# A change to a kernel

A Trainium2 kernel in raw Bass. Each change is traced through the code before it is run; then its result is given, and at the end why.

## The inputs

From the reference program:

~~~python
D_MODEL = 1024
BATCH = 1
SEQ = 512
DEPTH = 1
GRID_W = 64
CTX_LEN = 256
MLA_HEADS = 8
QK_NOPE = 64
QK_ROPE = 32
QK_DIM = QK_NOPE + QK_ROPE
V_DIM = 64
Q_LORA = 384
KV_LORA = 256
ROPE_THETA = 10000.0
Q_BLOCK = 128
F_GROUPS = 4
F_GROUP_DIM = 128
D_F = F_GROUPS * F_GROUP_DIM
OFF_Q = 0
OFF_KV = OFF_Q + Q_LORA
OFF_KPE = OFF_KV + KV_LORA
OFF_F = OFF_KPE + QK_ROPE
OFF_GA = OFF_F + D_F
OFF_GB = OFF_GA + D_MODEL
N_IN = OFF_GB + D_MODEL
N_EXPERTS = 16
D_EXPERT = 512
CAPACITY_FACTOR = 2
EPS = 1e-6
LRU_HEADS = 16
LRU_HEAD_DIM = 64
D_LRU = LRU_HEADS * LRU_HEAD_DIM
SC_GROUPS = 8
SC_GROUP_DIM = 64
D_SC = SC_GROUPS * SC_GROUP_DIM
D_MIX = D_LRU + D_SC
D_IN = 2 * D_LRU + 3 * D_SC
LRU_CONV_WIDTH = 4
SC_CONV_WIDTH = 3
RG_C = 8.0
D_FF = 3 * D_MODEL
FFN_CONV_WIDTH = 3
_drawn_inputs = setup_inputs
def setup_inputs(seed=0):
    out = dict(first_inputs(seed))
    for name, value in second_inputs(seed + 1).items():
        if name != "x":
            out[name + "_2"] = value
    return out
def setup_inputs(seed=0):
    import zlib
    import numpy as np
    out = dict(_drawn_inputs(seed))
    spreads = {}
    factors = {'ctx': 5.746,
     'c_ctx': 4.001,
     'b_mod': 3.425,
     'norm1_g': 8.0,
     'q_a_norm_g': 8.0,
     'kv_a_norm_g': 8.0,
     'w_q_up': 3.367,
     'q_norm_g': 8.0,
     'k_norm_g': 8.0,
     'norm2_g': 7.982,
     'norm1_g_2': 3.651,
     'lru_ba_2': 64.0,
     'lru_bx_2': 64.0,
     'norm2_g_2': 22.408,
     'final_g_2': 7.484,
     'lru_conv_b_2': 8.0}
    for name, (base, spread) in spreads.items():
        noise = np.random.default_rng([zlib.crc32(name.encode()), seed]).standard_normal(out[name].shape)
        drawn = base * np.exp(spread * noise) if base else spread * noise
        out[name] = __import__('jax').numpy.asarray(drawn.astype(out[name].dtype))
    for name, factor in factors.items():
        out[name] = (out[name] * factor).astype(out[name].dtype)
    return out
~~~

## The kernel

This version passes the check below. Parts that the changes do not touch are left out, as marked.

~~~python
import concourse.bass as bass
from concourse import mybir
from contextlib import ExitStack
F32 = mybir.dt.float32
F32R = mybir.dt.float32r
I32 = mybir.dt.int32
U32 = mybir.dt.uint32
ALU = mybir.AluOpType
ACT = mybir.ActivationFunctionType
AX = mybir.AxisListType
P = 128
T = 512
TC = 256
TK = T + TC
D = 1024
KD = D // P
EPS = 1e-6
H = 8
QK = 96
NOPE = 64
ROPE = 32
VD = 64
QL = 384 // P
KL = 256 // P
NF = 512 // P
TT = T // P
KT = TK // P
# ... lines 28 to 37 left out
CH = 2048
NRAW = 4
NHL = 3
NEX = 15
EX_CHUNKS = 12
SECTIONS = [("s1", 19, True), ("mod_b", 16, False), ("wo", 2, True), ("w_out", 4, True),
            ("w_in_2", 14, True), ("w_out_2", 6, True), ("ffn", 36, True)]
B = 128
S1_QKV, S1_KPE, S1_F, S1_DFT = 0, 44 * B, 46 * B, 80 * B
# ... lines 47 to 49 left out
HH = H // 2
# ... lines 51 to 57 left out
def q_block(half, k):
    i = half * QL + k
    return S1_Q + i // 5 * CH + i % 5 * QW
# ... lines 61 to 67 stand in the diff
    _n += _w
NCOLS = _n
class Order:
    def __init__(self):
        self.at = {}
    def add(self, *name):
        assert name not in self.at, name
        self.at[name] = len(self.at)
# ... lines 76 to 82 left out
        self.bank, self.freed, self.prev = [], [], []
# ... lines 84 to 92 left out
    def add(self, *name, by="dve", raw=(), split=(), bank=None):
        t = len(self.tiles)
        self.tiles.add(*name)
        b = self.banks[(t - self.start) % self.nb] if bank is None else bank
        self.bank.append(b)
        if isinstance(by, str):
            self.counts[by] += 1
            by = (by, self.counts[by])
        self.freed.append(by)
        self.prev.append(self.owner.get(b))
        self.owner[b] = t
        for c in raw:
            self.last_user["raw", c] = t
        for c in split:
            self.last_user["split", c] = t
    def freed_count(self, t):
        return self.freed[t][1]
def section_start(name, split_only):
    n = 0
    for s, k, split in SECTIONS:
# ... lines 113 to 119 left out
    def add(split):
        nonlocal ns, nr
        out.append((split, ns if split else nr))
        ns, nr = ns + split, nr + (not split)
    for name, k, split in SECTIONS:
# ... lines 125 to 132 left out
CHUNKS = raw_chunks()
RAW_OF_RAW = [n for n, (s, _) in enumerate(CHUNKS) if not s]
RAW_OF_SPLIT = [n for n, (s, _) in enumerate(CHUNKS) if s]
SPLIT0 = {s: section_start(s, True) for s, _, sp in SECTIONS if sp}
# ... lines 137 to 146 left out
def blocks(base, first, count, width=B):
    return range(base + first // CH, base + (first + count * width - 1) // CH + 1)
def split_steps():
    o = Order()
    for j in range(KD):
# ... lines 152 to 165 stand in the diff
            o.add("f_ch", g, 1)
# ... lines 167 to 189 left out
            o.add("ff", q, i)
# ... lines 191 to 198 stand in the diff
X_BANKS = (3, 4, 0, 1, 6, 0, 1, 6)
# ... lines 200 to 206 left out
def make_plan():
    p = Plan()
    s1 = SPLIT0["s1"]
# ... lines 210 to 216 left out
    p.add("ssqc_rows", by="act", bank=6)
# ... lines 218 to 245 stand in the diff
    for half in range(2):
# ... lines 247 to 257 left out
    def four_o(j, bank=None):
# ... lines 259 to 304 left out
    for t, half in X_TOK[2:4]:
        p.add("x_tok", t, half, by="act")
    p.add("aff_t", bank=7)
    for t, half in X_TOK[4:]:
# ... lines 309 to 334 left out
        for half in range(2):
# ... lines 336 to 372 left out
PLAN = make_plan()
TILE = PLAN.tiles
# ... lines 375 to 387 left out
SPLIT_DUE = [split_due(c) for c in range(NSPLIT)]
# ... lines 389 to 395 stand in the diff
            return nc.alloc_sbuf_tensor_at(name, shape, dt, offset=base + int(kb * 1024))
        def sem(name):
            return ctx.enter_context(nc.semaphore(name))
        raw = at("raw", 0, [P, NRAW, CH])
        w_hi = at("w_hi", 32, [P, NHL, CH], F32R)
        w_lo = at("w_lo", 56, [P, NHL, CH], F32R)
        ex_ring = at("ex_ring", 0, [P, NEX - 1, CH])
        R = 80
        x1 = at("x1", R + 96, [P, KD, T])
        cols = at("cols", R + 122.75, [P, NCOLS])
        mod = at("mod", R + 124.25, [P, 48, 2])
        ones = at("ones", R + 124.75, [P, P])
        ident = at("ident", R + 125.25, [P, P])
# ... lines 409 to 412 left out
        def part(off, n):
            return small[:, off:off + n]
        a1, a1c, a2 = part(0, 8), part(8, 8), part(16, 8)
        eps, csil = part(24, 1), part(32, 16)
        nc8, c8 = part(64, 8), part(72, 8)
        sp_z, sp_s, sp_s2, sp_p = part(80, 8), part(88, 8), part(96, 8), part(104, 8)
# ... lines 419 to 424 stand in the diff
        hc_lo = at("hc_lo", R + 40, [P, KD, TC], F32R)
# ... lines 426 to 430 left out
        mod_in = [at(f"mod_in{i}", R + kb, [P, KD, 2 * P]) for i, kb in enumerate((0, 16, 8, 24, 32, 40, 72, 80))]
        sum_x = at("sum_x", R + 106, [P, T])
# ... lines 433 to 440 stand in the diff
        cq_lo = at("cq_lo", R + 86, [P, QL, T], F32R)
        ckv_hi = at("ckv_hi", R + 92, [P, KL, TK], F32R)
        ckv_lo = at("ckv_lo", R + 98, [P, KL, TK], F32R)
        f_hi = at("f_hi", R + 32, [P, NF, T], F32R)
        f_lo = at("f_lo", R + 40, [P, NF, T], F32R)
        fc_hi = at("fc_hi", R + 48, [P, 2, 2, 2, 256], F32R)
# ... lines 447 to 462 stand in the diff
        sqs_q = at("sqs_q", R + 64, [P, 2, QW])
        q_sw = at("q_sw", R + 67, [P, HH, 2, 2, 8])
        q_tok = [at("q_tok0", R + 114, [P, TT, HH, QK]), at("q_tok1", R + 80, [P, TT, HH, QK])]
        sqs_k = at("sqs_k", R + 108, [P, 2, T])
        ks_v = at("ks_v", R + 120, [P, KT, H])
        ks_t = at("ks_t", R + 120.25, [P, KT, H])
        k_tok = [at(f"k_tok{t}", R + kb, [P, H, QK]) for t, kb in enumerate((104, 107, 110, 28, 12, 15))]
        r_q = at("r_q", R + 122, [P, 2, TT, HH])
        r_k = at("r_k", R + 122.125, [P, KT, H])
        qk_y = at("qk_y", R + 122.3125, [P, KT * H])
# ... lines 473 to 550 left out
        psum = nc.alloc_psum_tensor("psum", [P, 8, T], F32)
# ... lines 552 to 558 left out
        w_lo_done = sem("w_lo_done")
# ... lines 560 to 563 left out
        freed_act = sem("freed_act")
        freed_dve = sem("freed_dve")
        hi_done = sem("hi_done")
        lo_done = sem("lo_done")
        cols_in = sem("cols_in")
        consts_in = sem("consts_in")
        ident_in = sem("ident_in")
        cpad_zero = sem("cpad_zero")
# ... lines 572 to 577 stand in the diff
        x_again = sem("x_again")
        wab_in = sem("wab_in")
        silu_done = sem("silu_done")
        sq_done = sem("sq_done")
# ... lines 582 to 585 left out
        pre_done = sem("pre_done")
        act_seq = sem("act_seq")
        dve_seq = sem("dve_seq")
        ones_done = sem("ones_done")
        kr_done = sem("kr_done")
# ... lines 591 to 602 left out
        rcol_done = sem("rcol_done")
# ... lines 604 to 648 left out
        def col(name, j=0, n=1):
# ... lines 650 to 655 stand in the diff
        def _(sp):
            sp.dma_start(cols[:], cols_d).then_inc(cols_in, 16)
            def load(n, slot):
                sp.dma_start(raw[:, slot, :], stream[n, :, :]).then_inc(raw_full[slot], 16)
            for i in range(4):
                sp.dma_start(x0[:, 2 * i:2 * i + 2, :], x_d[:, 2 * i:2 * i + 2, :]).then_inc(x_in[i], 16)
            sp.dma_start(ident[:], ident_d).then_inc(ident_in, 16)
# ... lines 663 to 672 left out
            sp.wait_ge(tile_full, TILE["ssqx_rows"] + 1)
            load_mod(6)
            load_mod(7)
            sp.dma_start(c0[:], ctx_d).then_inc(ctx_in, 16)
            load(3, 3)
# ... lines 678 to 685 stand in the diff
                if split:
                    sp.wait_ge(w_lo_done, k + 1)
                else:
                    sp.wait_ge(macc_done, k + 1)
# ... lines 690 to 698 left out
                    sp.wait_ge(tile_full, LAST["split", LAST_SPLIT - NHL + (i - NRAW) // 2] + 1)
# ... lines 700 to 741 left out
            def lo(c, slot, raw_slot):
                pool.wait_ge(w_hi_done, c + 1)
                if LAST_SPLIT <= c < LAST_SPLIT + NHL:
                    pool.wait_ge(ex_used, last_in(4 + NHL + slot) + 1)
                if c == LAST_SPLIT + 1:
                    pool.wait_ge(lo_done, SPLITS["g", KD - 1] + 1)
                    w = slice(0, CH // 2)
                    nc.gpsimd.tensor_tensor(w_lo[:, slot, w], raw[:, raw_slot, w], w_hi[:, slot, w].bitcast(F32),
                                            ALU.subtract).then_inc(w_lo_half, 1)
                    w = slice(CH // 2, CH)
                    nc.gpsimd.tensor_tensor(w_lo[:, slot, w], raw[:, raw_slot, w], w_hi[:, slot, w].bitcast(F32),
                                            ALU.subtract).then_inc(w_lo_done, 1)
                    return
                nc.gpsimd.tensor_tensor(w_lo[:, slot, :], raw[:, raw_slot, :], w_hi[:, slot, :].bitcast(F32),
                                        ALU.subtract).then_inc(w_lo_done, 1)
# ... lines 757 to 783 left out
        def _(pe):
            mm = nc.tensor.matmul
            seen = [0]
            def open_tile(*name):
                t = TILE[name]
                prev = PLAN.prev[t]
                if prev is not None:
                    pe.wait_ge(freeing[PLAN.freed[prev][0]], PLAN.freed_count(prev))
                return psum[:, PLAN.bank[t], :]
            def weights(base, off, width):
                c, o = base + off // CH, off % CH
                assert o + width <= CH
                if c == 0 and seen[0] == 0 and o + width <= CH // 2:
                    if o == 0:
                        pe.wait_ge(w_lo_first, 1)
                    return w_hi[:, 0, o:o + width], w_lo[:, 0, o:o + width]
                if c == LAST_SPLIT + 1 and o + width <= CH // 2:
                    if o == 0:
                        pe.wait_ge(w_lo_half, 1)
                elif c + 1 > seen[0]:
                    pe.wait_ge(w_lo_done, c + 1)
                    seen[0] = c + 1
                return w_hi[:, c % NHL, o:o + width], w_lo[:, c % NHL, o:o + width]
            def mm3(o, w, x, start, stop):
                mm(o, w[0], x[0], start=start, stop=False)
                mm(o, w[0], x[1], start=False, stop=False)
                return mm(o, w[1], x[0], start=False, stop=stop)
            def done(ins):
                ins.then_inc(tile_full, 1)
            def project(o, base, off, width, ks, x_of):
                for i, k in enumerate(ks):
                    last = mm3(o, weights(base, off + i * width, width), x_of(k), i == 0, i == len(ks) - 1)
                return last
# ... lines 817 to 842 left out
            def columns(o, at, src, tiles, rows=P, start=True, stop=True):
                for t in range(tiles):
                    last = mm(o[:, at + t:at + t + 1], src[:, t * P:(t + 1) * P], one[0:rows, :],
                              start=start and t == 0, stop=stop, skip_group_check=True)
                return last
            def broadcast(o, at, tiles, rows=P):
                for t in range(tiles):
                    last = mm(o[0:rows, t * P:(t + 1) * P], rcol[:, at + t:at + t + 1].to_broadcast([P, rows]), ident[:],
                              start=True, stop=True)
                return last
            rcols = [0]
            def wait_rcol():
                rcols[0] += 1
                pe.wait_ge(rcol_done, rcols[0])
# ... lines 857 to 893 left out
            first = [open_tile("cq", j) for j in range(QL)] + [open_tile("ckv", j) for j in range(KL)]
# ... lines 895 to 898 left out
            for k in range(KD):
                for i in range(QL + KL):
# ... lines 901 to 915 left out
                    if k == 6 and i == QL + KL - 1:
                        o = open_tile("bc_c")
# ... lines 918 to 925 stand in the diff
                for k in ks:
                    pe.wait_ge(lo_done, SPLITS["hc", k] + 1)
# ... lines 928 to 956 stand in the diff
                    pe.wait_ge(lo_done, SPLITS["f", g] + 1)
                    for half in range(2):
                        o = open_tile("f_ch", g, half)
                        for t in range(2):
                            tok = slice((2 * half + t) * P, (2 * half + t + 1) * P)
# ... lines 962 to 974 stand in the diff
                        o = open_tile(name, g - 1)
                        a = slice(part * P, part * P + P)
                        for t in range(TT):
                            x_hi, x_lo = weights(s1, S1_DFT + t * T, T)
# ... lines 979 to 1414 left out
        def _(act):
            A = nc.scalar.activation
# ... lines 1417 to 1428 left out
            def take(*name):
                split_weights(TILE[name])
                full(act, *name)
                return bank(*name)
            def hi(dst, src, **kw):
                A(dst, src, ACT.Identity if "bias" in kw else ACT.Copy, **kw).then_inc(hi_done, 1)
            pres = [0]
            def hi_of_pre(dst, src, **kw):
                pres[0] += 1
                act.wait_ge(pre_done, pres[0])
                hi(dst, src, **kw)
# ... lines 1440 to 1454 left out
            for g in range(4):
                if g == 3:
                    act.wait_ge(ctx_in, 16)
                    A(sq_c0[:], c0[:], ACT.Square).then_inc(sq_done, 1)
                rows_copy(g)
                if g == 0:
                    act.wait_ge(raw_full[0], 16)
                    A(w_hi[:, 0, 0:CH // 2], raw[:, 0, 0:CH // 2], ACT.Copy).then_inc(w_hi_first, 1)
                for j in range(2 * g, 2 * g + 2):
                    h_hi_part(j)
# ... lines 1465 to 1499 stand in the diff
                if g >= 1:
                    A(four_sin[:, g % 2, :], take("four_s", g - 1)[:, 0:FH], ACT.Copy).then_inc(freed_act, 1)
# ... lines 1502 to 1514 left out
            for j in range(KD):
                A(gbf[:, j, :], take("gb", j), ACT.Sigmoid).then_inc(freed_act, 1)
            for j in range(KD // 2):
                split_weights(TILE["four_o", j])
            for t in range(KT):
                o = take("uk", t)
                if t >= 2:
# ... lines 1522 to 1528 stand in the diff
                if part == 0:
                    hi(q_hi[h % 2][0:QK, :], take("qT", h)[0:QK, :], scale=gain("q_gain"))
# ... lines 1531 to 1655 left out
            def lru_gates(j):
                A(lru_a[:, j, :], take("lru_r", j), ACT.Sigmoid, bias=col("lru_ba_2", j)).then_inc(freed_act, 1)
                o = take("lru_i", j)
                for s in range(2):
                    a, b = slice(s * HD, s * HD + HD), slice((1 - s) * HD, (1 - s) * HD + HD)
                    ins = A(lru_b[a, j, :], o[b, :], ACT.Sigmoid, bias=cols[a, COLS["lru_bx_2"] + j:COLS["lru_bx_2"] + j + 1])
                ins.then_inc(lru_i_done, 1)
                act.wait_ge(freed_act, PLAN.freed_count(TILE["lru_r", j]))
                A(lru_v[:, j, :], lru_a[:, j, :], ACT.Tanh, scale=c8[:, j:j + 1]).then_inc(av_done, 1)
# ... lines 1665 to 1671 stand in the diff
# ... lines 1672 to 1732 left out
        def _(dve):
            V = nc.vector
            n = [0]
            def link(ins):
                n[0] += 1
                ins.then_inc(dve_seq, 1)
                dve.wait_ge(dve_seq, n[0])
            def pre_(ins):
                ins.then_inc(pre_done, 1)
            def lo(dst, src, hi_part, *name):
                dve.wait_ge(hi_done, SPLITS[name] + 1)
                return V.tensor_tensor(dst, src, hi_part.bitcast(F32), ALU.subtract)
            def take(*name):
                full(dve, *name)
                return bank(*name)
            def free(ins):
                ins.then_inc(freed_dve, 1)
# ... lines 1750 to 1777 left out
            def inverse_norms(src, n, groups):
                v_, t, y = src[:, 32:32 + n], src[:, 48:48 + n], ny[:, 0:n]
                for a, m, scale in groups:
                    link(V.tensor_scalar(v_[:, a:a + m], src[:, a:a + m], scale, EPS, ALU.mult, ALU.add))
                newton(v_, t, y, rcol[:, 0:n]).then_inc(rcol_done, 1)
# ... lines 1783 to 1791 left out
            def norm(count, mk_pre, mk_lo, first=0):
                for j in range(first, count + 1):
                    if j < count:
                        pre_(mk_pre(j))
                    if j > first:
                        mk_lo(j - 1).then_inc(lo_done, 1)
# ... lines 1798 to 1824 left out
            inverse_norms(take("ssq_cc"), 2, [(0, 2, 1.0 / D)])
# ... lines 1826 to 1883 stand in the diff
                    for half in range(2):
                        o = take("f_ch", g, half)
                        dve.wait_ge(hi_done, SPLITS["f_ch", g, half] + 1)
                        V.tensor_tensor(fc_lo[:, g % 2, half, :, :], o.rearrange("p (t c) -> p t c", t=2),
                                        fc_hi[:, g % 2, half, :, :].bitcast(F32), ALU.subtract).then_inc(lo_done, 1)
                if g >= 1:
                    dve.wait_ge(freed_act, PLAN.freed_count(TILE["four_s", g - 1]))
# ... lines 1891 to 1893 left out
# ... lines 1894 to 1903 stand in the diff
# ... lines 1904 to 1907 left out
                    ins = V.tensor_reduce(v_[:, t * HH:(t + 1) * HH], sqs_q[:, n % 2, :].rearrange("p (h d) -> p h d", h=HH),
# ... lines 1909 to 1917 stand in the diff
                for t in range(TT):
                    o = bank("uq", half, t)[:, 0:QW].rearrange("p (h d) -> p h d", h=HH)
                    o_sw = o[:, :, NOPE:QK].rearrange("p h (a f c) -> p h a f c", a=2, f=2)
                    r = r_q[:, half, t, :].unsqueeze(2)
                    dst = q_tok[half][:, t, :, :]
                    sin = rope_t[:, TT + t, :].rearrange("p (a f c) -> p a f c", a=2, f=2)
                    V.tensor_tensor(dst[:, :, NOPE:QK], o[:, :, NOPE:QK],
                                    rope_t[:, t, :].unsqueeze(1).to_broadcast([P, HH, ROPE]), ALU.mult)
                    for f in range(2):
                        ins = V.tensor_tensor(q_sw[:, :, :, f, :], o_sw[:, :, :, 1 - f, :],
# ... lines 1928 to 1958 left out
            for t in range(KT):
                dve.wait_ge(ksq_done, t + 1)
# ... lines 1961 to 1974 stand in the diff
# ... lines 1975 to 2025 left out
            link(V.scalar_tensor_tensor(out=a2, in0=mod[:, 4 * KD:5 * KD, 0], scalar=1.0, in1=col("norm2_g", 0, KD),
                                        op0=ALU.add, op1=ALU.mult))
# ... lines 2028 to 2143 left out
            V.tensor_tensor(aff_2[:, :, :, 1], aff[:], aff_2[:, :, :, 0].bitcast(F32), ALU.subtract).then_inc(affs_done, 1)
            def pair_rows(i):
                V.tensor_copy(pair_r[:, i % 2, :].rearrange("p (e c) -> p e c", e=2),
                              ident[0:NE, 2 * i:2 * i + 2].unsqueeze(2).to_broadcast([NE, 2, CAP])).then_inc(pair_done, 1)
            pair_rows(0)
# ... lines 2149 to 2155 stand in the diff
            link(V.tensor_tensor(sp_s2, sp_z, sp_z, ALU.mult))
# ... lines 2157 to 2318 left out
def kernel(**inputs):
# ... lines 2320 to 2331 left out
        for off, p in parts:
# ... lines 2333 to 2336 left out
    norm = 1.0 / np.sqrt(T * P)
# ... lines 2338 to 2340 left out
    dftc = np.concatenate([np.cos(angc) * norm, np.sin(angc) * norm], axis=1).astype(f)
    nfreq = ROPE // 4
    inv = (1.0 / (f(10000.0) ** (np.arange(nfreq, dtype=f) / f(nfreq)))).astype(f)
    rope = np.zeros((ROPE, 2, T), f)
    for axis, pos in enumerate((tt // 64, tt % 64)):
        an = (pos.astype(f)[:, None] * inv[None, :]).astype(f)
        an = np.concatenate([an, an], axis=1).T
        rope[axis * 16:axis * 16 + 16, 0] = np.cos(an)
# ... lines 2349 to 2364 stand in the diff
             for q in range(4) for base in (0, D) for k in range(KD)]
    mod = tiles(w_mod)[:, 8 * CH:]
# ... lines 2367 to 2380 left out
    for half in range(2):
        for k in range(QL):
            parts.append((q_block(half, k), wqu[k * P:(k + 1) * P, half * QW:(half + 1) * QW]))
    s1 = pad(parts, 19 * CH)
# ... lines 2385 to 2411 left out
    stream = np.concatenate([(split_part if split else mod)[:, k * CH:(k + 1) * CH] for split, k in CHUNKS] + ex + mod_a, axis=1)
    stream = np.ascontiguousarray(stream.reshape(P, -1, CH).transpose(1, 0, 2))
    assert stream.shape[0] == len(CHUNKS) + PAIRS * EX_CHUNKS + KD, (stream.shape, len(CHUNKS))
    cols = np.zeros((P, NCOLS), f)
# ... lines 2416 to 2422 left out
    cols[:QK, COLS["q_gain"]] = 1.0
# ... lines 2424 to 2430 stand in the diff
    cols[:, COLS["sel"]:COLS["sel"] + NE] = (np.arange(P)[:, None] % 32 == np.arange(NE)[None, :])
    cols[:, COLS["tok"]:COLS["tok"] + 2 * TT] = np.repeat(np.arange(TT) * P, 2)[None, :] + np.arange(P)[:, None]
# ... lines 2433 to 2435 left out
    def chan(x):
# ... lines 2437 to 2443 stand in the diff
    out = nc.dram_tensor("out", (P, TT, D), F32, kind="ExternalOutput").ap()
# ... lines 2445 to 2449 left out
~~~

## The check

Each version is built for the chip and then run in the instruction-level simulator with its race detector on. The run must end, and the outputs must be finite and agree with the reference within bounds. A version can fail by a data race, a semaphore race, a deadlock, NaN or inf, wrong values, a read of memory that it has not written, or a refusal by the build. The simulator fills memory that was never written with NaN and refuses most reads of bytes that still belong to an earlier tile.

## Change 1, to the kernel above

~~~diff
--- before.py
+++ after.py
@@ -61,7 +61,7 @@
 COLS = {}
 _n = 0
 for _name, _w in [("norm1_g", 8), ("b_mod", 48), ("q_a_norm_g", QL), ("kv_a_norm_g", KL), ("q_gain", 1),
-                  ("k_norm_g", 1), ("k_gain", 1), ("norm2_g", 8), ("cond", 16), ("norm1_g_2", 8), ("lru_conv_w_2", 32),
+                  ("k_gain", 1), ("norm2_g", 8), ("cond", 16), ("norm1_g_2", 8), ("lru_conv_w_2", 32),
                   ("lru_conv_b_2", 8), ("lru_ba_2", 8), ("lru_bx_2", 8), ("lru_lambda_2", 8),
                   ("sc_conv_w_2", 12), ("norm2_g_2", 8), ("ffn_conv_w_2", 144), ("final_g_2", 8), ("slot", 1), ("sel", NE), ("tok", 2 * TT)]:
     COLS[_name] = _n
@@ -152,14 +152,14 @@
         o.add("h", j)
     for j in range(KD):
         o.add("hc", j)
-    o.add("f", 0)
-    o.add("f", 1)
     for j in range(QL):
         o.add("cq", j)
     for j in range(KL):
         o.add("ckv", j)
-    o.add("f", 2)
-    o.add("f", 3)
+    for j in range(KL):
+        o.add("ckv_c", j)
+    for g in range(NF):
+        o.add("f", g)
     for g in range(NF + 1):
         if g < NF:
             o.add("f_ch", g, 0)
@@ -191,8 +191,7 @@
     return o
 SPLITS = split_steps()
 RES2 = 2 * KD + PAIRS * KD
-PRE_Q = 2 * KD + QL + KL
-PRE_SC = PRE_Q + KD
+PRE_SC = 3 * KD
 PRE_FF = PRE_SC + SC + LRU
 GATES_AFTER = {3: (0,), 4: (1, 2), 5: (3,), 6: (4,), 7: (5,)}
 GATES_LAST = (6, 7)
@@ -218,28 +217,23 @@
     p.add("ssq_cc", by=("rcol_done", 2), bank=7)
     p.add("bc_c", by=("pre_done", 2 * KD), bank=6)
     for j in range(QL):
-        p.add("cq", j, split=(s1, s1 + 2), bank=j)
+        p.add("cq", j, by=("lo_done", SPLITS["cq", j] + 1), split=(s1, s1 + 2), bank=j)
     for j in range(KL):
-        p.add("ckv", j, split=(s1, s1 + 1), bank=QL + j)
-    p.add("kpe", 0, split=blocks(s1, S1_KPE, 2), bank=5)
-    p.add("ckv_c", split=(s1 + 1,), bank=7)
+        p.add("ckv", j, by=("lo_done", SPLITS["ckv", j] + 1), split=(s1, s1 + 1), bank=QL + j)
+    p.add("kpe", 0, by="act", bank=5)
+    p.add("ckv_c", by=("lo_done", SPLITS["ckv_c", KL - 1] + 1), split=(s1 + 1,), bank=7)
     p.phase(6)
-    p.add("kpe", 1, split=blocks(s1, S1_KPE, 2))
-    p.add("f", 0, by=("lo_done", SPLITS["f", 0] + 1), split=blocks(s1, S1_F, 8))
-    p.add("ssq_c", by=("rcol_done", 3))
-    p.add("f", 1, by=("lo_done", SPLITS["f", 1] + 1), split=blocks(s1, S1_F + 8 * B, 8))
-    p.add("bc_cq", by=("pre_done", 2 * KD + QL))
-    p.add("bc_ckv", 0, by=("pre_done", PRE_Q))
-    p.add("bc_ckv", 1, by=("pre_done", PRE_Q))
-    p.add("rot_k")
-    p.add("f", 2, by=("lo_done", SPLITS["f", 2] + 1), split=blocks(s1, S1_F + 16 * B, 8))
-    p.add("f", 3, by=("lo_done", SPLITS["f", 3] + 1), split=blocks(s1, S1_F + 24 * B, 12))
+    p.add("kpe", 1, by="act")
+    for g in range(NF):
+        p.add("f", g, by=("lo_done", SPLITS["f", g] + 1), split=blocks(s1, S1_F + g * 8 * B, 8 if g < NF - 1 else 12))
+        if g == 1:
+            p.add("kr", by=("kr_done", 1), bank=6)
+        if g == 2:
+            p.add("ssq_c", by=("rcol_done", 3), bank=7)
     for g in range(NF + 1):
         if g < NF:
             p.add("f_ch", g, 0, by=("lo_done", SPLITS["f_ch", g, 0] + 1))
             p.add("f_ch", g, 1, by=("lo_done", SPLITS["f_ch", g, 1] + 1))
-        if g == 1:
-            p.add("kr", by=("kr_done", 1), bank=6)
         if g >= 1:
             p.add("four_s", g - 1, by="act", split=blocks(s1, S1_DFT, 16))
             p.add("four", g - 1, by=("four_done", g), split=blocks(s1, S1_DFT, 16))
@@ -389,7 +383,7 @@
 FFN0 = TILE["ff_g", 0, 0]
 FFN_TILES = 2 * FQ + KD
 FFN_CHUNKS = 9
-def build(nc, stream, cols_d, x_d, ctx_d, router_d, wab_d, rope_d, rope_t_d, rot_d, dftc_d, ident_d, iota_d, xt_d, out):
+def build(nc, stream, cols_d, x_d, ctx_d, router_d, wab_d, rope_t_d, dftc_d, ident_d, iota_d, xt_d, out):
     with ExitStack() as ctx:
         base = 16512
         def at(name, kb, shape, dt=F32):
@@ -419,6 +413,7 @@
         mx2, mxq, gcol = part(112, 8), part(120, 4), part(128, 8)
         ny, rcol, kpe_s = part(136, 10), part(146, 10), part(156, KT)
         shift_r = part(168, NE)
+        r2 = part(212, 10)
         h_hi = at("h_hi", R + 0, [P, KD, T], F32R)
         h_lo = at("h_lo", R + 16, [P, KD, T], F32R)
         hc_hi = at("hc_hi", R + 32, [P, KD, TC], F32R)
@@ -433,8 +428,6 @@
         sum_c = at("sum_c", R + 100, [P, TC])
         mod_rows = at("mod_rows", R + 101, [P, 2, T])
         cpad = at("cpad", R + 105, [P, KD, 32])
-        cqg = at("cqg", R + 48, [P, QL, T])
-        ckvg = at("ckvg", R + 54, [P, KL, TK])
         sq_q = at("sq_cq", R + 60, [P, QL, T])
         sq_kv = at("sq_ckv", R + 66, [P, KL, TK])
         cq_hi = at("cq_hi", R + 80, [P, QL, T], F32R)
@@ -447,16 +440,17 @@
         fc_lo = at("fc_lo", R + 56, [P, 2, 2, 2, 256], F32R)
         ga = at("ga", R + 48, [P, KD, T])
         gbf = at("gbf", R + 64, [P, KD, T])
-        kraw = at("kraw", R + 104, [QK, TK])
-        sqk = at("sqk", R + 107, [QK, TK])
-        rk = at("rk", R + 110, [QK, T])
-        rope_t = at("rope_t", R + 112, [P, 2 * TT + 2, ROPE])
+        k_rows = at("k_rows", R + 104, [2 * ROPE, TK])
+        w_kpe = at("w_kpe", R + 107, [P, KD, 2, ROPE], F32R)
+        rope_t = at("rope_t", R + 111.75, [P, 2 * TT + 4, ROPE])
+        rope_k = at("rope_k", R + 115, [P, 2 * TT, ROPE])
+        k_raw = at("k_raw", R + 116, [P, KT, ROPE])
+        k_sq = at("k_sq", R + 116.75, [P, KT, ROPE])
+        k_sw = at("k_sw", R + 117.5, [P, TT, 2, 2, 8])
         kr_tok = at("kr_tok", R + 113.25, [P, KT, ROPE])
-        rope_cs = at("rope_cs", R + 115, [QK, 2, T])
         dftc = at("dftc", R + 119, [P, 256])
         dftc_hi = at("dftc_hi", R + 120, [P, 256], F32R)
         dftc_lo = at("dftc_lo", R + 121, [P, 256], F32R)
-        rotm = at("rotm", R + 122, [QK, QK])
         macc = at("macc", R + 104, [P, 4, 2, B])
         four_f = at("four_f", R + 72, [P, 2, T])
         four_sin = at("four_sin", R + 76, [P, 2, FH])
@@ -572,6 +566,8 @@
         macc_done = sem("macc_done")
         modb_done = sem("modb_done")
         latent_sums = sem("latent_sums")
+        latent_columns_done = sem("latent_columns_done")
+        kpe_packed = sem("kpe_packed")
         modin_full = [sem(f"modin_full{i}") for i in range(KD)]
         x_in = [sem(f"x_in{i}") for i in range(4)]
         ctx_in = sem("ctx_in")
@@ -650,6 +646,7 @@
             return cols[:, COLS[name] + j:COLS[name] + j + n]
         def bank(*name):
             return psum[:, PLAN.bank[TILE[name]], :]
+        s1_kpe = SPLIT0["s1"] + S1_KPE // CH, S1_KPE % CH
         def full(eng, *name):
             eng.wait_ge(tile_full, TILE[name] + 1)
         @block.sync
@@ -678,8 +675,6 @@
             sp.dma_start(dftc[:], dftc_d).then_inc(consts_in, 16)
             sp.dma_start(iota[:], iota_d).then_inc(consts_in, 16)
             sp.dma_start(router[:], router_d).then_inc(consts_in, 16)
-            sp.dma_start(rotm[:], rot_d).then_inc(consts_in, 16)
-            sp.dma_start(rope_cs[NOPE:QK, :, :], rope_d).then_inc(consts_in, 16)
             sp.dma_start(rope_t[:], rope_t_d).then_inc(consts_in, 16)
             def refill(n):
                 split, k = CHUNKS[n - NRAW]
@@ -918,8 +913,14 @@
                         wait_rcol()
                         done(broadcast(o, 0, 2))
             def rope_rows(s):
-                o = open_tile("kpe", s)
-                done(project(o[0:ROPE, 0:TC if s else T], s1, S1_KPE, ROPE, ks, hcx if s else hx))
+                o = open_tile("kpe", s)[:, 0:TC if s else T]
+                pe.wait_ge(kpe_packed, 2)
+                for k in ks:
+                    both = w_kpe[:, k, :, :].rearrange("p s m -> p (s m)")
+                    x_hi, x_lo = (hcx if s else hx)(k)
+                    mm(o[0:2 * ROPE, :], both, x_hi, start=k == 0, stop=False)
+                    last = mm(o[0:2 * ROPE, :], both, x_lo, start=False, stop=k == KD - 1)
+                done(last)
             rope_rows(0)
             o = open_tile("ckv_c")
             for j in range(KL):
@@ -928,29 +929,34 @@
                     last = mm3(o[:, j * TC:(j + 1) * TC], weights(s1, ckv_block(j, k), B), hcx(k), k == 0, k == KD - 1)
             done(last)
             rope_rows(1)
-            pe.wait_ge(consts_in, 16 * 6)
-            def fourier_in(g):
-                done(project(open_tile("f", g), s1, S1_F + g * 8 * B, B, ks, hx))
+            pe.wait_ge(consts_in, 16 * 4)
+            def fourier_in(g, behind=lambda k: None):
+                o = open_tile("f", g)
+                for k in ks:
+                    last = mm3(o, weights(s1, S1_F + (g * 8 + k) * B, B), hx(k), k == 0, k == KD - 1)
+                    if k == KD - 1:
+                        done(last)
+                    behind(k)
+            def latent_columns(k):
+                o = psum[:, PLAN.bank[TILE["ssq_c"]], :]
+                if k == 0:
+                    pe.wait_ge(latent_sums, 4)
+                for t in range(2 * k, min(2 * k + 2, TT + KT)):
+                    src, at_ = (sq_q, t) if t < TT else (sq_kv, t - TT)
+                    last = mm(o[:, t:t + 1], src[:, 0, at_ * P:(at_ + 1) * P], one, start=t == 0, stop=True,
+                              skip_group_check=True)
+                    if t == TT + KT - 1:
+                        last.then_inc(latent_columns_done, 1)
             fourier_in(0)
-            o = open_tile("ssq_c")
-            pe.wait_ge(latent_sums, 4)
-            columns(o, 0, sq_q[:, 0, :], TT)
-            columns(o, TT, sq_kv[:, 0, :], KT, start=False)
-            pe.wait_ge(act_seq, 3)
+            fourier_in(1)
+            o = open_tile("kr")
+            pe.wait_ge(freed_act, PLAN.freed_count(TILE["kpe", 1]))
             for t in range(KT):
-                last = mm(o[:, TT + KT + t:TT + KT + t + 1], sqk[NOPE:QK, t * P:(t + 1) * P], one[NOPE:QK, :],
-                          start=False, stop=True, skip_group_check=True)
+                last = nc.tensor.transpose(o[:, t * 2 * ROPE:(t + 1) * 2 * ROPE], k_rows[:, t * P:(t + 1) * P],
+                                           ident[0:2 * ROPE, 0:2 * ROPE])
             done(last)
-            fourier_in(1)
-            o3 = open_tile("bc_cq"), open_tile("bc_ckv", 0), open_tile("bc_ckv", 1)
-            wait_rcol()
-            done(broadcast(o3[0], 0, TT))
-            done(broadcast(o3[1], TT, TT))
-            done(broadcast(o3[2], 2 * TT, 2))
-            o = open_tile("rot_k")
-            pe.wait_ge(freed_dve, PLAN.freed_count(TILE["kpe", 1]))
-            done(mm(o[0:QK, :], rotm[NOPE:QK, :], kraw[NOPE:QK, 0:T], start=True, stop=True))
-            fourier_in(2)
+            open_tile("ssq_c")
+            fourier_in(2, latent_columns)
             fourier_in(3)
             for g in range(NF + 1):
                 if g < NF:
@@ -962,13 +968,6 @@
                             last = mm3(o[:, t * 256:(t + 1) * 256], (f_hi[:, g, tok], f_lo[:, g, tok]),
                                        (dftc_hi[:], dftc_lo[:]), True, True)
                         done(last)
-                if g == 1:
-                    o = open_tile("kr")
-                    pe.wait_ge(freed_dve, PLAN.freed_count(TILE["rot_k"]))
-                    for t in range(KT):
-                        last = nc.tensor.transpose(o[:, t * ROPE:(t + 1) * ROPE], kraw[NOPE:QK, t * P:(t + 1) * P],
-                                                   ident[NOPE:QK, NOPE:QK])
-                    done(last)
                 if g >= 1:
                     pe.wait_ge(lo_done, SPLITS["f_ch", g - 1, 1] + 1)
                     for name, part, first, n in (("four_s", 1, FH, FH), ("four", 0, 0, FH + 2)):
@@ -1465,35 +1464,41 @@
                     if j == 0:
                         A(w_hi[:, 0, CH // 2:CH], raw[:, 0, CH // 2:CH], ACT.Copy).then_inc(w_hi_done, 1)
                         nsplit[0] += 1
+                if g == 2:
+                    c, off = s1_kpe
+                    act.wait_ge(w_lo_done, c + 1)
+                    for part_, w in enumerate((w_hi, w_lo)):
+                        A(w_kpe[:, :, part_, :], w[:, c % NHL, off:off + KD * ROPE].bitcast(F32)
+                          .rearrange("p (k m) -> p k m", k=KD), ACT.Copy).then_inc(kpe_packed, 1)
             A(sum_c[:], take("ssqc_rows")[:, 0:TC], ACT.Copy).then_inc(freed_act, 1)
             for j in range(KD):
                 hi_of_pre(hc_hi[:, j, :], pre[:, j % 2, 0:TC], bias=mod[:, j, 1:2])
-            act.wait_ge(consts_in, 16 * 6)
+            act.wait_ge(consts_in, 16 * 4)
             A(dftc_hi[:], dftc[:], ACT.Copy).then_inc(act_seq, 1)
             def square(dst, src):
                 A(dst, src, ACT.Square).then_inc(sq_done, 1)
             for j in range(QL):
-                square(sq_q[:, j, :], take("cq", j))
+                o = take("cq", j)
+                square(sq_q[:, j, :], o)
+                hi(cq_hi[:, j, :], o, scale=col("q_a_norm_g", j))
             for j in range(KL):
-                square(sq_kv[:, j, 0:T], take("ckv", j))
-            square(sq_kv[:, :, T:TK], take("ckv_c").rearrange("p (j t) -> p j t", j=KL))
-            for s in range(2):
-                w = slice(T, TK) if s else slice(0, T)
-                A(sqk[NOPE:QK, w], take("kpe", s)[0:ROPE, 0:w.stop - w.start], ACT.Square).then_inc(act_seq, 1)
-            hi(f_hi[:, 0, :], take("f", 0))
-            hi(f_hi[:, 1, :], take("f", 1))
-            for j in range(QL):
-                hi_of_pre(cq_hi[:, j, :], cqg[:, j, :])
+                o = take("ckv", j)
+                square(sq_kv[:, j, 0:T], o)
+                if j == 0:
+                    act.wait_ge(lo_done, SPLITS["hc", KD - 1] + 1)
+                hi(ckv_hi[:, j, 0:T], o, scale=col("kv_a_norm_g", j))
+            A(k_rows[:, 0:T], take("kpe", 0)[0:2 * ROPE, :], ACT.Copy).then_inc(freed_act, 1)
+            o = take("ckv_c")
+            square(sq_kv[:, :, T:TK], o.rearrange("p (j t) -> p j t", j=KL))
             for j in range(KL):
-                hi_of_pre(ckv_hi[:, j, :], ckvg[:, j, :])
-            hi(f_hi[:, 2, :], take("f", 2))
-            hi(f_hi[:, 3, :], take("f", 3))
+                hi(ckv_hi[:, j, T:TK], o[:, j * TC:(j + 1) * TC], scale=col("kv_a_norm_g", j))
+            A(k_rows[:, T:TK], take("kpe", 1)[0:2 * ROPE, 0:TC], ACT.Copy).then_inc(freed_act, 1)
+            for g in range(NF):
+                hi(f_hi[:, g, :], take("f", g))
             for g in range(NF + 1):
                 if g < NF:
                     for half in range(2):
                         o = take("f_ch", g, half)
-                        if g == 0:
-                            act.wait_ge(lo_done, SPLITS["ckv", KL - 1] + 1)
                         if g >= 2:
                             full(act, "four", g - 2)
                         hi(fc_hi[:, g % 2, half, :, :], o.rearrange("p (t c) -> p t c", t=2))
@@ -1522,7 +1527,7 @@
                     act.wait_ge(ksum_done, t - 1)
                 A(sqs_k[:, t % 2, :], o, ACT.Square).then_inc(ksq_done, 1)
             for t in range(KT):
-                A(v[:, t, :], take("v", t), ACT.Copy).then_inc(freed_act, 1)
+                A(v[:, t, :], take("v", t), ACT.Copy, scale=rcol[:, TT + t:TT + t + 1]).then_inc(freed_act, 1)
             def gain(name):
                 return cols[0:QK, COLS[name]:COLS[name] + 1]
             def head_hi(h, part):
@@ -1665,7 +1670,7 @@
             def lru_decay():
                 for j in range(LRU):
                     A(lru_a[:, j, :], lru_a[:, j, :], ACT.Exp, scale=nc8[:, j:j + 1]).then_inc(act_seq, 1)
-                    act.wait_ge(act_seq, 4 + j + 1)
+                    act.wait_ge(act_seq, 2 + j + 1)
                     if j >= 2:
                         act.wait_ge(v_ready, j - 1)
                     A(a_sq[j % 2][:], lru_a[:, j, :], ACT.Square).then_inc(a_sq_done, 1)
@@ -1826,58 +1831,61 @@
             norm(KD, mk0(c0, a1c, take("bc_c")[:, 0:TC], "hc"), lo0(hc_lo, hc_hi, 1, "hc", TC))
             dve.wait_ge(act_seq, 1)
             link(V.tensor_tensor(dftc_lo[:], dftc[:], dftc_hi[:].bitcast(F32), ALU.subtract))
-            nsq = 5
-            for j in range(QL):
-                o = take("cq", j)
-                nsq += 1
-                dve.wait_ge(sq_done, nsq)
-                free(V.tensor_scalar(cqg[:, j, :], o, col("q_a_norm_g", j), None, ALU.mult))
+            def latent_lo(dst, src, hi_part, gain, *name):
+                dve.wait_ge(hi_done, SPLITS[name] + 1)
+                V.scalar_tensor_tensor(out=dst, in0=src, scalar=gain, in1=hi_part.bitcast(F32), op0=ALU.mult,
+                                       op1=ALU.subtract).then_inc(lo_done, 1)
             sums = [0]
-            def latent_sum(dst, src):
+            def latent_sum(dst, src, squares):
+                dve.wait_ge(sq_done, 5 + squares)
                 V.tensor_tensor(dst, dst, src, ALU.add).then_inc(latent_sums, 1)
                 sums[0] += 1
                 dve.wait_ge(latent_sums, sums[0])
+            for j in range(QL):
+                latent_lo(cq_lo[:, j, :], take("cq", j), cq_hi[:, j, :], col("q_a_norm_g", j), "cq", j)
+            for j in range(KL):
+                latent_lo(ckv_lo[:, j, 0:T], take("ckv", j), ckv_hi[:, j, 0:T], col("kv_a_norm_g", j), "ckv", j)
             for j in range(1, QL):
-                latent_sum(sq_q[:, 0, :], sq_q[:, j, :])
+                latent_sum(sq_q[:, 0, :], sq_q[:, j, :], j + 1)
+            o = take("ckv_c")
             for j in range(KL):
-                o = take("ckv", j)
-                nsq += 1
-                dve.wait_ge(sq_done, nsq)
-                free(V.tensor_scalar(ckvg[:, j, 0:T], o, col("kv_a_norm_g", j), None, ALU.mult))
-            latent_sum(sq_kv[:, 0, 0:T], sq_kv[:, 1, 0:T])
-            o = take("ckv_c")
-            dve.wait_ge(sq_done, nsq + 1)
-            V.tensor_scalar(ckvg[:, 0, T:TK], o[:, 0:TC], col("kv_a_norm_g", 0), None, ALU.mult)
-            free(V.tensor_scalar(ckvg[:, 1, T:TK], o[:, TC:T], col("kv_a_norm_g", 1), None, ALU.mult))
-            latent_sum(sq_kv[:, 0, T:TK], sq_kv[:, 1, T:TK])
-            for s in range(2):
-                w = slice(0, T) if s == 0 else slice(T, TK)
-                o = take("kpe", s)
-                dve.wait_ge(act_seq, 2 + s)
-                free(V.tensor_scalar(kraw[NOPE:QK, w], o[0:ROPE, 0:TC if s else T],
-                                     cols[NOPE:QK, COLS["k_norm_g"]:COLS["k_norm_g"] + 1], None, ALU.mult))
-            dve.wait_ge(freed_dve, PLAN.freed_count(TILE["kpe", 1]))
+                latent_lo(ckv_lo[:, j, T:TK], o[:, j * TC:(j + 1) * TC], ckv_hi[:, j, T:TK], col("kv_a_norm_g", j), "ckv_c", j)
+            latent_sum(sq_kv[:, 0, 0:T], sq_kv[:, 1, 0:T], QL + KL)
+            latent_sum(sq_kv[:, 0, T:TK], sq_kv[:, 1, T:TK], QL + KL + 1)
             def evac_lo(dst, hi_part, *name):
                 o = take(*name)
                 dve.wait_ge(hi_done, SPLITS[name] + 1)
                 V.tensor_tensor(dst, o, hi_part.bitcast(F32), ALU.subtract).then_inc(lo_done, 1)
+            def rope_tables(i, dst):
+                for a in range(2):
+                    link(V.tensor_tensor(dst[:, a * TT:(a + 1) * TT, :], rope_t[:, a * TT:(a + 1) * TT, :],
+                                         rope_t[:, 2 * TT + 2 * i + a, :].unsqueeze(1).to_broadcast([P, TT, ROPE]), ALU.mult))
+            def rotary_keys():
+                o = take("kr")[:, 0:KT * 2 * ROPE].rearrange("p (t s d) -> p t s d", s=2, d=ROPE)
+                link(V.tensor_copy(k_raw[:], o[:, :, 0, :]))
+                V.tensor_tensor(k_raw[:], o[:, :, 1, :], k_raw[:], ALU.add).then_inc(kr_done, 1)
+                dve.wait_ge(kr_done, 1)
+                link(V.tensor_tensor(k_sq[:], k_raw[:], k_raw[:], ALU.mult))
+                V.tensor_reduce(kpe_s, k_sq[:], AX.X, ALU.add)
+                V.tensor_tensor(kr_tok[:, TT:KT, :], k_raw[:, TT:KT, :],
+                                rope_t[:, 2 * TT + 2, :].unsqueeze(1).to_broadcast([P, KT - TT, ROPE]), ALU.mult)
+                V.tensor_tensor(kr_tok[:, 0:TT, :], k_raw[:, 0:TT, :], rope_k[:, 0:TT, :], ALU.mult)
+                view = lambda x: x.rearrange("p t (a f c) -> p t a f c", a=2, f=2)
+                src, sin = view(k_raw[:, 0:TT, :]), view(rope_k[:, TT:2 * TT, :])
+                for t in range(TT):
+                    ins = V.tensor_tensor(k_sw[:, t, :, :, :], src[:, t, :, ::-1, :], sin[:, t, :, :, :], ALU.mult)
+                link(ins)
+                link(V.tensor_tensor(kr_tok[:, 0:TT, :], kr_tok[:, 0:TT, :], k_sw[:].rearrange("p t a f c -> p t (a f c)"),
+                                     ALU.add))
             evac_lo(f_lo[:, 0, :], f_hi[:, 0, :], "f", 0)
-            link(V.tensor_copy(kpe_s, take("ssq_c")[:, TT + KT:TT + 2 * KT]))
-            inverse_norms(take("ssq_c"), 10, [(0, 4, 1.0 / (QL * P)), (4, 6, 1.0 / (KL * P))])
+            rope_tables(1, rope_k)
             evac_lo(f_lo[:, 1, :], f_hi[:, 1, :], "f", 1)
-            r = take("bc_cq")
-            norm(QL, lambda j: V.tensor_tensor(cqg[:, j, :], cqg[:, j, :], r, ALU.mult),
-                 lambda j: lo(cq_lo[:, j, :], cqg[:, j, :], cq_hi[:, j, :], "cq", j))
-            r0, r1 = take("bc_ckv", 0), take("bc_ckv", 1)[:, 0:TC]
-            def ckv_pre(j):
-                V.tensor_tensor(ckvg[:, j, 0:T], ckvg[:, j, 0:T], r0, ALU.mult)
-                return V.tensor_tensor(ckvg[:, j, T:TK], ckvg[:, j, T:TK], r1, ALU.mult)
-            norm(KL, ckv_pre, lambda j: lo(ckv_lo[:, j, :], ckvg[:, j, :], ckv_hi[:, j, :], "ckv", j))
-            o = take("rot_k")
-            link(V.tensor_tensor(rk[NOPE:QK, :], o[NOPE:QK, :], rope_cs[NOPE:QK, 1, :], ALU.mult))
-            link(V.tensor_tensor(kraw[NOPE:QK, 0:T], kraw[NOPE:QK, 0:T], rope_cs[NOPE:QK, 0, :], ALU.mult))
-            free(V.tensor_tensor(kraw[NOPE:QK, 0:T], kraw[NOPE:QK, 0:T], rk[NOPE:QK, :], ALU.add))
+            rotary_keys()
             evac_lo(f_lo[:, 2, :], f_hi[:, 2, :], "f", 2)
+            dve.wait_ge(latent_columns_done, 1)
+            inverse_norms(bank("ssq_c"), 10, [(0, 4, 1.0 / (QL * P)), (4, 6, 1.0 / (KL * P))])
+            dve.wait_ge(rcol_done, 3)
+            V.tensor_tensor(r2, rcol, rcol, ALU.mult)
             evac_lo(f_lo[:, 3, :], f_hi[:, 3, :], "f", 3)
             for g in range(NF + 1):
                 if g < NF:
@@ -1894,10 +1902,7 @@
                     V.tensor_tensor(y[:, T - 1:FH:-1], o[:, 1:FH], s[:, 1:FH], ALU.subtract).then_inc(four_done, 1)
                     dve.wait_ge(four_done, g)
                     lo(f_lo[:, g - 1, :], y, f_hi[:, g - 1, :], "four", g - 1).then_inc(lo_done, 1)
-            V.tensor_copy(kr_tok[:].rearrange("p t d -> p (t d)"), take("kr")[:, 0:KT * ROPE]).then_inc(kr_done, 1)
-            for i in range(2):
-                w = rope_t[:, i * TT:(i + 1) * TT, :]
-                link(V.tensor_tensor(w, w, rope_t[:, 2 * TT + i, :].unsqueeze(1).to_broadcast([P, TT, ROPE]), ALU.mult))
+            rope_tables(0, rope_t)
             def q_sums(half):
                 v_ = bank("uq", half, 0)[:, QW:QW + TT * HH]
                 for t in range(TT):
@@ -1909,9 +1914,13 @@
                                           AX.X, ALU.add)
                     ins.then_inc(qsum_done, 1)
                 dve.wait_ge(qsum_done, half * TT + TT)
+                rows_of = lambda r: r[:, 0:TT].unsqueeze(2).to_broadcast([P, TT, HH])
+                link(V.tensor_tensor(v_.rearrange("p (t h) -> p t h", h=HH), v_.rearrange("p (t h) -> p t h", h=HH),
+                                     rows_of(r2), ALU.mult))
                 link(V.tensor_scalar(v_, v_, 1.0 / QK, EPS, ALU.mult, ALU.add))
                 link(newton(v_, bank("uq", half, 0)[:, QW + 32:QW + 32 + TT * HH], qk_y[:, 0:TT * HH],
                             r_q[:, half, :, :].rearrange("p t h -> p (t h)")))
+                link(V.tensor_tensor(r_q[:, half, :, :], r_q[:, half, :, :], rows_of(rcol), ALU.mult))
             def q_rows(half):
                 if half == 1:
                     full(dve, "uq", 1, TT - 1)
@@ -1961,14 +1970,17 @@
                 V.tensor_reduce(ks_v[:, t, :], sqs_k[:, t % 2, :].rearrange("p (h d) -> p h d", h=H), AX.X, ALU.add)\
                     .then_inc(ksum_done, 1)
             dve.wait_ge(ksum_done, KT)
+            link(V.tensor_tensor(ks_v[:], ks_v[:], r2[:, TT:TT + KT].unsqueeze(2).to_broadcast([P, KT, H]), ALU.mult))
             link(V.tensor_tensor(ks_v[:], ks_v[:], kpe_s.unsqueeze(2).to_broadcast([P, KT, H]), ALU.add))
             link(V.tensor_scalar(ks_v[:], ks_v[:], 1.0 / QK, EPS, ALU.mult, ALU.add))
             flat = lambda a: a[:].rearrange("p t h -> p (t h)")
             link(newton(flat(ks_v), flat(ks_t), qk_y[:], flat(r_k)))
+            r_nope = qk_y[:].rearrange("p (t h) -> p t h", h=H)
+            link(V.tensor_tensor(r_nope, r_k[:], rcol[:, TT:TT + KT].unsqueeze(2).to_broadcast([P, KT, H]), ALU.mult))
             for t in range(KT):
                 r = r_k[:, t, :].unsqueeze(2)
                 V.tensor_tensor(k_tok[t][:, :, 0:NOPE], bank("uk", t).rearrange("p (h d) -> p h d", h=H),
-                                r.to_broadcast([P, H, NOPE]), ALU.mult)
+                                r_nope[:, t, :].unsqueeze(2).to_broadcast([P, H, NOPE]), ALU.mult)
                 V.tensor_tensor(k_tok[t][:, :, NOPE:QK], kr_tok[:, t, :].unsqueeze(1).to_broadcast([P, H, ROPE]),
                                 r.to_broadcast([P, H, ROPE]), ALU.mult).then_inc(ktok_done, 1)
             full(dve, "v", KT - 1)
@@ -2149,7 +2161,7 @@
             pair_rows(1)
             picks(2)
             picks(3)
-            dve.wait_ge(act_seq, 4)
+            dve.wait_ge(act_seq, 2)
             link(V.tensor_scalar(sp_s2, sp_z, 2.0, None, ALU.add))
             link(V.reciprocal(sp_s2, sp_s2))
             link(V.tensor_tensor(sp_z, sp_z, sp_s2, ALU.mult))
@@ -2349,16 +2361,12 @@
         rope[axis * 16:axis * 16 + 16, 1] = np.sin(an)
     swap = (np.arange(ROPE) // 16) * 16 + (np.arange(ROPE) + 8) % 16
     sign = np.where(np.arange(ROPE) % 16 < 8, -1.0, 1.0).astype(f)
-    rope_t = np.zeros((P, 2 * TT + 2, ROPE), f)
+    rope_t = np.zeros((P, 2 * TT + 4, ROPE), f)
     rope_t[:, :TT] = rope[:, 0].T.reshape(TT, P, ROPE).transpose(1, 0, 2)
     rope_t[:, TT:2 * TT] = (rope[:, 1].T * sign).reshape(TT, P, ROPE).transpose(1, 0, 2)
-    rope_t[:, 2 * TT] = a["q_norm_g"][0][NOPE:]
-    rope_t[:, 2 * TT + 1] = a["q_norm_g"][0][NOPE:][swap]
-    rot = np.zeros((QK, QK), f)
-    for b0 in (NOPE, NOPE + 16):
-        for i in range(8):
-            rot[b0 + 8 + i, b0 + i] = -1.0
-            rot[b0 + i, b0 + 8 + i] = 1.0
+    for i, name in enumerate(("q_norm_g", "k_norm_g")):
+        rope_t[:, 2 * TT + 2 * i] = a[name][0][NOPE:]
+        rope_t[:, 2 * TT + 2 * i + 1] = a[name][0][NOPE:][swap]
     iota = np.broadcast_to(np.arange(1, CAP + 1, dtype=f), (P, CAP))
     w_mod = a["w_mod"][0]
     mod_a = [w_mod[k * P:(k + 1) * P, base + q * 2 * P:base + (q + 1) * 2 * P]
@@ -2424,7 +2432,6 @@
     cols[:NOPE, COLS["q_gain"]] = a["q_norm_g"][0][:NOPE]
     cols[:QK, COLS["k_gain"]] = 1.0
     cols[:NOPE, COLS["k_gain"]] = a["k_norm_g"][0][:NOPE]
-    cols[:QK, COLS["k_norm_g"]] = a["k_norm_g"][0]
     cond = np.stack([a["c"][0].reshape(KD, P), a["c_ctx"].reshape(KD, P)], axis=1)
     cols[:, COLS["cond"]:COLS["cond"] + 16] = cond.reshape(16, P).T
     cols[:, COLS["slot"]] = np.arange(P) % CAP + 1
@@ -2437,7 +2444,7 @@
         return np.ascontiguousarray(x.T.reshape(KD, P, -1).transpose(1, 0, 2))
     arrays = {"stream": stream, "cols": cols, "x": chan(a["x"][0]), "ctx": chan(a["ctx"][0]),
               "router": np.ascontiguousarray(a["w_router"][0].reshape(KD, P, NE).transpose(1, 0, 2)), "wab": wab,
-              "rope": rope, "rope_t": rope_t, "rot": rot, "dftc": dftc, "ident": np.eye(P, dtype=f),
+              "rope_t": rope_t, "dftc": dftc, "ident": np.eye(P, dtype=f),
               "iota": np.ascontiguousarray(iota)}
     nc = bacc.Bacc("TRN2", target_bir_lowering=False, num_devices=1)
     aps = [nc.dram_tensor(f"in_{k}", v.shape, F32, kind="ExternalInput").ap() for k, v in arrays.items()]
~~~

### Trace

1. The diff, hunk by hunk.
- `COLS`: `k_norm_g` is removed.
- `split_steps`: `cq`, `ckv`, new `ckv_c`, then `f` 0 to 3. `PRE_Q` goes, and `PRE_SC = 3 * KD`.
- Plan: `cq`, `ckv`, `ckv_c` are freed by `lo_done`, `kpe` by ACT. `bc_cq`, `bc_ckv` 0 and 1, and `rot_k` go. `kr` stays in bank 6 and moves after `f` 1, `ssq_c` moves to bank 7 after `f` 2.
- SBUF: `r2`, `k_rows`, `w_kpe`, `rope_k`, `k_raw`, `k_sq`, `k_sw` are new, `rope_t` moves, and `cqg`, `ckvg`, `kraw`, `sqk`, `rk`, `rope_cs`, `rotm` go.
- Semaphores: `latent_columns_done` and `kpe_packed` are new. SP loses two constant DMAs.
- PE: `rope_rows`, `fourier_in`, `latent_columns`, and transposes of `k_rows`.
- ACT: packs `w_kpe`, makes the latent hi parts from PSUM, scales `v`, and shifts `act_seq` from 4 to 2.
- DVE: latent lo parts, rotary keys, and the `r2` and `rcol` factors in the q and k norms.
- Host: the tables and the array list follow.

2. Column and constant counts. `q_gain` and `k_gain` remain and no printed read of `k_norm_g` is left. The constant DMAs fall by two, and both waits go from `16 * 6` to `16 * 4`. ACT no longer makes the two `sqk` increments, so `4 + j + 1` becomes `2 + j + 1` and `dve.wait_ge(act_seq, 4)` becomes 2. These agree.

3. Pre counts. Previously `PRE_Q + KD` was 16 + 3 + 2 + 8 = 29. Now it is 24. The five latent `pre_` increments are gone, so the difference of five agrees.

4. SBUF positions, in KiB from R. `k_rows` is 768 × 4 = 3072 bytes, 104 to 107. `w_kpe` is 8 × 2 × 32 × 4 = 2048 bytes, 107 to 109. `rope_t` is 12 × 32 × 4 = 1536 bytes, 111.75 to 113.25. `kr_tok` ends at 114, `rope_k` spans 115 to 116, `k_raw` to 116.75, `k_sq` to 117.5, `k_sw` to 118. None of these overlap one another.

5. Does ACT's `sqs_k` meet `rope_t`? `sqs_k` is 4 KiB, 108 to 112, so the last 64 floats of slot 1 lie on cos rows 0 and 1. DVE reads those rows in `q_rows(1)`, and ACT writes slot 1 at `uk` 1. In ACT's stream that follows `A(gbf[:, j, :], take("gb", j), ACT.Sigmoid)`. `gbf` 1 spans 66 to 68 and covers `q_sw` at 67, which `q_rows` also uses. Anything protecting `q_sw` from `gbf` 1 therefore also puts the `rope_t` reads first, but the freeing entries of `uq` and `gb` are left out. This stays a lesser risk.

6. The kpe pack. `S1_KPE` = 5632 gives chunk 2, offset 1536, and 256 columns end at 1792, inside 2048. ACT at `g == 2` waits `w_lo_done` ≥ 3. Pool's `lo` needs `w_hi_done` ≥ 3, which ACT itself increments. Does ACT split chunks 1 and 2 before that point? The printed lines show chunk 0 only. `rows_copy` and `h_hi_part` are left out and may do the rest. This is undecided.

7. The 64-row kpe product. `both` has 64 columns, hi in rows 0 to 31 and lo in 32 to 63. Two matmuls per k give hi·(x_hi + x_lo) and lo·(x_hi + x_lo). The transposes put 6 × 64 = 384 columns in bank 6, and DVE adds the halves. It copies one to SBUF first, so the add has only one PSUM tensor input, as the Trainium skill (PSUM) requires. Values are sound.

8. The banks after `p.phase(6)`, counting explicit-bank tiles in the index: `kpe` 1 is 0 (bank 0), `f` 0 is 1, `f` 1 is 2, `kr` is 3 (bank 6), `f` 2 is 4, `ssq_c` is 5 (bank 7), `f` 3 is 6 (bank 0). `f` 3 waits for ACT's copy of `kpe` 1. `f_ch` 0,0 takes bank 1 after `f` 0. `ssq_c` in bank 7 waits for `ckv_c`'s last lo. That lo needs neither `f` 2 nor `ssq_c`, so no cycle arises there.

9. The latent columns. In `fourier_in(2, latent_columns)`, k = 0 does t = 0, 1; k = 2 does 4, 5; k = 4 does 8, 9 and increments `latent_columns_done`. k = 5 to 7 do nothing. DVE waits 1 and reads `bank("ssq_c")`. The `latent_sums` total is 2 + 2 = 4, matching PE's wait. The data handoff is ordered.

10. Which tiles increment `tile_full`? `full` is `eng.wait_ge(tile_full, TILE[name] + 1)`, so every tile in the order must be followed by exactly one `done`. Let n be the index of `kpe` 1. The plan gives `f` 0 = n+1, `f` 1 = n+2, `kr` = n+3, `f` 2 = n+4, `ssq_c` = n+5, `f` 3 = n+6, `f_ch` 0,0 = n+7. PE's `done` calls leave these values: `kpe` 1 n+1, `f` 0 n+2, `f` 1 n+3, `kr` n+4, `f` 2 n+5. For `ssq_c` the code has only `open_tile("ssq_c")` and `last.then_inc(latent_columns_done, 1)`, with no `done`. `f` 3 then brings the value to n+6.

11. Is there a second `done` that makes this up? Inside `fourier_in`, `if k == KD - 1: done(last)` fires once per call. `rope_rows`, `ckv_c` and `kr` have one each. The previous code closed `ssq_c` with `done(last)` after its `sqk` columns. The other removed tiles (`bc_cq`, two `bc_ckv`, `rot_k`) lost four `add` lines and four `done` calls together. Only `ssq_c` keeps its index and loses its increment. Nothing printed restores it, and the unprinted lines are unchanged from a version whose counts met.

12. Following the shortage. `take("f", 3)` wants n+7 while `f` 3 leaves n+6. PE goes on to `f_ch` 0,0, whose wait is on `lo_done` for `f` 0, and its `done` supplies n+7. So `f` 3 is merely late. `f_ch` 0,0 waits for n+8, met by `f_ch` 0,1. At g = 1 PE waits for `f_ch` 0,1's lo, which needs n+9, met by `f_ch` 1,0. In the last Fourier round `f_ch` 3,1 is covered by `four_s` 2, closed at g = 3. From here every consumer sees its tile one `done` late. Where PE needs the consumer of the tile it has just finished, both stop. At the latest this is the final tile: its consumer wants the full count, and the total is one short for ever.

13. `wait_rcol` on PE is also called one time fewer, while `inverse_norms` still makes the third `rcol_done` increment. Any later `wait_rcol()` would ask for one too few and could pass early, reading `rcol` before it is written. Whether such a call exists stands in lines left out.

14. Weighing. The missing `tile_full` increment is certain on every schedule and must end in a stop. Step 6 would also be a stop if it holds. Steps 5 and 13 are possible races that rest on unseen lines; the one in step 13 could only be met first if a later `wait_rcol` precedes the point where PE depends on its newest tile. The forecast is a deadlock on `tile_full`.

Verdict before the run: it deadlocks (chance of passing: 4 in 100).

### Result

The version failed with a data race.

~~~text
PsumBankConflict: PSUM bank conflict (core 0): DVE READ(psum) and the earlier Activation READ(psum) both use PSUM bank 7, partitions 0-31, and nothing orders them: the earlier instruction is Activation instruction #51 and engine DVE is only synchronized with Activation instructions through #50.
Prior Instruction I-7455 : ACT Activation out=[dt.float32r@ckv_hi_86_set+1280:[[1536, 128], [1, 256]]] in=[dt.float32@psum_set+3840:[[4096, 128], [1, 256]], 0, dt.float32@cols_54_set+60:[[356, 128], [1, 1]], 0] func=ActivationFunctionType.Copy  update:S[hi_done]++1
Current Instruction I-8882 : DVE TensorScalarPtr wait:S[hi_done]>=22 out=[dt.float32r@ckv_lo_87_set+512:[[1536, 128], [1, 256]]] in=[dt.float32@psum_set+3584:[[4096, 128], [1, 256]], dt.float32@cols_54_set+59:[[356, 128], [1, 1]], dt.float32@ckv_hi_86_set+512:[[1536, 128], [1, 256]]] op0=AluOpType.mult reverse0=False op1=AluOpType.subtract reverse1=False apply_transpose=False is_tensor_scalar_addr=False is_scalar_tensor_tensor=True is_tensor_tensor_scan=False negate_second_output=False  update:S[lo_done]++1
~~~

## Trying a fix

The message pairs ACT's `hi` of `ckv_c` 1 with DVE's `latent_lo` of `ckv_c` 0. Both halves lie in bank 7, at +3840 and +3584. `SPLITS["ckv_c", 0]` is 16 + 3 + 2 = 21, so DVE waits `hi_done` for 22, while ACT's second read gives 23. The change split this bank's latent work into two interleaved reads. DVE must wait for `KL - 1` before its first read; a per-half wait protects bytes only. The slip of steps 10 to 12 also remains: `ssq_c` has no `done`. Its final column must follow `f` 2's `done`, because the plan puts `ssq_c` after `f` 2. Step 13's dropped `wait_rcol` needs restoring too, since later calls likely exist in left-out lines.

~~~diff
--- before.py
+++ after.py
@@ -567,5 +567,4 @@
         modb_done = sem("modb_done")
         latent_sums = sem("latent_sums")
-        latent_columns_done = sem("latent_columns_done")
         kpe_packed = sem("kpe_packed")
         modin_full = [sem(f"modin_full{i}") for i in range(KD)]
@@ -942,10 +941,10 @@
                 if k == 0:
                     pe.wait_ge(latent_sums, 4)
-                for t in range(2 * k, min(2 * k + 2, TT + KT)):
+                for t in range(k * (TT + KT) // KD, (k + 1) * (TT + KT) // KD):
                     src, at_ = (sq_q, t) if t < TT else (sq_kv, t - TT)
                     last = mm(o[:, t:t + 1], src[:, 0, at_ * P:(at_ + 1) * P], one, start=t == 0, stop=True,
                               skip_group_check=True)
                     if t == TT + KT - 1:
-                        last.then_inc(latent_columns_done, 1)
+                        done(last)
             fourier_in(0)
             fourier_in(1)
@@ -959,4 +958,5 @@
             fourier_in(2, latent_columns)
             fourier_in(3)
+            wait_rcol()
             for g in range(NF + 1):
                 if g < NF:
@@ -1849,4 +1849,5 @@
                 latent_sum(sq_q[:, 0, :], sq_q[:, j, :], j + 1)
             o = take("ckv_c")
+            dve.wait_ge(hi_done, SPLITS["ckv_c", KL - 1] + 1)
             for j in range(KL):
                 latent_lo(ckv_lo[:, j, T:TK], o[:, j * TC:(j + 1) * TC], ckv_hi[:, j, T:TK], col("kv_a_norm_g", j), "ckv_c", j)
@@ -1883,5 +1884,5 @@
             rotary_keys()
             evac_lo(f_lo[:, 2, :], f_hi[:, 2, :], "f", 2)
-            dve.wait_ge(latent_columns_done, 1)
+            full(dve, "ssq_c")
             inverse_norms(bank("ssq_c"), 10, [(0, 4, 1.0 / (QL * P)), (4, 6, 1.0 / (KL * P))])
             dve.wait_ge(rcol_done, 3)
~~~

DVE now starts on bank 7 only after ACT's last read there. The ten columns end at k = 7, after `f` 2's `done`, so `ssq_c` supplies the missing `tile_full` increment in plan order. The restored `wait_rcol` needs only PE work already issued, so it forms no cycle. The remaining risk lies in the overlap of `sqs_k` and `rope_t`, the new uses of `rcol`, and left-out counts, none of which the first run reached. Chance of passing: 72 in 100.

The patched version passed the check.

The pass, in the simulator and not on a chip, confirms the patch as a whole and that it cures the reported conflict. Neither the added `done` nor `wait_rcol` was tested alone, and the latter rests on a guess at left-out lines. It makes PE wait for the third `rcol_done` before `f_ch` 0, where `rcols[0] += 1` would keep the count. "none of which the first run reached" is unproven for left-out counts.

## Why change 1 failed

The case is decided by bank and quadrant, not by columns: two engines that read one bank × quadrant must be ordered even where their columns are disjoint. Before the change, DVE waited `sq_done` for `nsq + 1`, which came after ACT's only read of `ckv_c`.

The second fault, which was recounted and not run alone, has its own rule. `full` compares `tile_full` with a tile's index plus one, so each tile in the plan needs one `done`, and the count that a consumer waits for must cover the `done` of its tile.

A chip would be exposed to the first fault whenever the two reads overlap in time. The Trainium skill (PSUM) says that ScalarE and VectorE reads of one bank and quadrant at once raise `PSUM_COLLISION` and mostly return wrong data, disjoint columns included. This kernel on a chip: not run.

The trace in hindsight. No step compared the waits in DVE's `ckv_c` loop with ACT's reads of the same bank; step 1 only listed "latent lo parts". Step 8 tested bank 7 only for a cycle over slots and did not ask whether the tile's two readers were ordered.

Step 14 ranked the stop first, but this handoff comes earlier in both engines' streams. The recount of steps 10 and 11 holds: `ssq_c` has an index and no `done`. The deadlock itself was not run, since the race ended the run, and the patched version no longer lacks that `done`. Step 13's suspicion stays undecided: the patched version restores the wait, but no run tested it without one.

To carry over. When a change lets two engines take one PSUM tile in parts, check that every two accesses by different engines to one bank and quadrant are ordered, one way or the other. A wait for the part handed over does not order the other engine's later accesses to that bank and quadrant.
